# A change to a kernel

A Trainium2 kernel in Tile. Each change is traced through the code before it is run; then its result is given, and at the end why.

## The inputs

From the reference program:

~~~python
D_MODEL = 1024
BATCH = 1
SEQ = 512
DEPTH = 2
DEC_BATCH = 8
DEC_SEQ = 4
PAST_LEN = 1024
PAGE_SIZE = 128
N_MIXERS = 2
N_HGRN = (DEPTH + 1) // 2
N_DSA = DEPTH // 2
MEM_WIDTH = D_MODEL // 4
TOK_WIDTH = D_MODEL - MEM_WIDTH
MEM_HEADS = 4
MEM_HD = MEM_WIDTH // MEM_HEADS
N_MEM = 256
HGRN_DK = 128
HGRN_HEADS = TOK_WIDTH // HGRN_DK
HGRN_CHUNK = 32
HEAD_DIM = 128
N_Q_HEADS = TOK_WIDTH // HEAD_DIM
N_KV_HEADS = 2
IDX_HEADS = 8
IDX_DIM = 64
TOPK_MAX = 256
Q_BLOCK = 128
ROPE_THETA = 10000.0
D_FF = 2816
CONV_W = 3
EPS = 1e-6
HGRN_COLS = 4 * TOK_WIDTH + MEM_WIDTH
DSA_SIZES = (N_Q_HEADS * HEAD_DIM, N_KV_HEADS * HEAD_DIM, N_KV_HEADS * HEAD_DIM,
             IDX_HEADS * IDX_DIM, IDX_DIM, IDX_HEADS)
DSA_COLS = sum(DSA_SIZES) + MEM_WIDTH
kernel_name = 'hgrn2_dsa_memory_hybrid_step'
~~~

The reference program's inputs, by name, type and shape:

~~~text
x_prompt: float32 [1, 512, 1024]
x_sample: float32 [8, 4, 1024]
cache_k: float32 [1, 80, 128, 2, 128]
cache_v: float32 [1, 80, 128, 2, 128]
cache_idx_k: float32 [1, 80, 128, 64]
cache_mem_k: float32 [2, 8, 256, 4, 64]
cache_mem_v: float32 [2, 8, 256, 4, 64]
state_hgrn: float32 [1, 8, 6, 128, 128]
state_ffn_conv: float32 [2, 8, 2, 2816]
page_table: int32 [8, 8]
mem_prompt: float32 [1, 256, 1024]
norm_mix: float32 [2, 1024]
norm_ffn: float32 [2, 1024]
w_in_hgrn: float32 [1, 1024, 3328]
hgrn_lb_logits: float32 [2, 768]
hgrn_out_norm: float32 [1, 128]
w_in_dsa: float32 [1, 1024, 2120]
dsa_q_norm: float32 [1, 128]
dsa_k_norm: float32 [1, 128]
idx_k_norm: float32 [1, 64]
w_mem_kv: float32 [2, 1024, 512]
mem_q_norm: float32 [2, 64]
mem_k_norm: float32 [2, 64]
w_out: float32 [2, 1024, 1024]
w_ffn_gate: float32 [2, 1024, 2816]
w_ffn_up: float32 [2, 1024, 2816]
ffn_conv_w: float32 [2, 3, 2816]
ffn_conv_b: float32 [2, 2816]
w_ffn_down: float32 [2, 2816, 1024]
~~~

## The kernel

This version passes the check below. Parts that the changes do not touch are left out, as marked.

~~~python
import numpy as np
from contextlib import ExitStack
import concourse.bass as bass
import concourse.tile as tile
from concourse import mybir
F32 = mybir.dt.float32
F32R = mybir.dt.float32r
BF16 = mybir.dt.bfloat16
I32 = mybir.dt.int32
AF = mybir.ActivationFunctionType
ALU = mybir.AluOpType
AX = mybir.AxisListType
D = 1024
NS, NP = 32, 512
NT = NS + NP
HT = NT // 2
# ... lines 17 to 21 left out
TOK = 768
# ... lines 23 to 28 left out
class Pack:
    def __init__(self):
        self.parts, self.at, self.n = [], {}, 0
    def add(self, name, a):
        a = np.asarray(a)
        a = a.reshape(a.shape[0], -1)
        if a.shape[0] < 128:
            a = np.concatenate([a, np.zeros((128 - a.shape[0], a.shape[1]), a.dtype)])
        self.at[name] = (self.n, a.shape[1])
        self.parts.append(a)
        self.n += a.shape[1]
    def array(self):
        return np.ascontiguousarray(np.concatenate(self.parts, 1))
def feat(v):
    v = np.asarray(v)
    return np.moveaxis(v.reshape(v.shape[:-1] + (-1, 128)), -1, 0)
def unit_fm(w):
    return [w.reshape(8, 128, 128).transpose(1, 0, 2).reshape(128, 1024)]
def unit_tm(w, kt):
    n = w.shape[1]
    return [a.transpose(1, 0, 2).reshape(128, 1024) for a in w.reshape(8 // kt, kt, 128, n)]
def units_down(w, half):
    b = [w[(half * HF + f) * 128:(half * HF + f + 1) * 128, d * 128:(d + 1) * 128]
         for d in range(8) for f in range(HF)]
    return [np.stack(b[i:i + 8], 1).reshape(128, 1024) for i in range(0, len(b), 8)]
IQ_PERM = np.concatenate([np.concatenate([np.arange(32) + 64 * (2 * j + e) + 32 * half
                                          for half in range(2) for e in range(2)]) for j in range(4)])
def weight_units(i, order):
    cols = lambda w, a, n=128: w[:, a:a + n]
    wh, wd = i["w_in_hgrn"][0], i["w_in_dsa"][0]
    ik = np.concatenate([wd[:, 1792:1864], np.zeros((D, 56), wd.dtype)], 1)
    wiq = wd[:, 1280:1792][:, IQ_PERM]
    make = {
# ... lines 62 to 68 stand in the diff
        "ik": lambda: unit_fm(ik),
        "iq": lambda j: unit_fm(cols(wiq, 128 * j)),
        "dtm": lambda c: unit_tm(cols(wd, c, 256), 4),
        "dfm": lambda c: unit_fm(cols(wd, c)),
        "mq": lambda l: unit_tm(cols((wh, wd)[l], (4 * TOK, 1864)[l], 256), 4),
    }
    return np.stack([u for name, *args in order for u in make[name](*args)])
def params(i):
    p = Pack()
    p.add("g_mix", feat(i["norm_mix"]))
    p.add("g_mq", np.concatenate([np.asarray(i["mem_q_norm"])] * 2, 1).T)
    p.add("lbl", feat(i["hgrn_lb_logits"]))
    p.add("g_out", feat(i["hgrn_out_norm"]))
    p.add("g_ffn", feat(i["norm_ffn"]))
# ... lines 83 to 85 left out
    rep = lambda a: np.broadcast_to(np.asarray(a).reshape(1, -1), (128, np.asarray(a).size))
# ... lines 87 to 96 left out
def constants():
# ... lines 98 to 107 left out
    c.add("nbias", nb.reshape(32, 4, 8).transpose(1, 0, 2).reshape(128, 8))
# ... lines 109 to 127 left out
    c.add("steps", np.broadcast_to(steps.reshape(1, -1), (128, steps.size)).view(f))
# ... lines 129 to 131 left out
    m = np.ones((128, NT), f)
    m[:, 0:NS:TS] = 0
    m[:, NS::32] = 0
    tb.append(m)
    pos = positions()
    co, si = angles(64, pos)
    tb.append(np.concatenate([co, co], 1).T)
    tb.append(np.concatenate([si, -si], 1).T)
    co, si = angles(32, pos)
    tb.append(np.concatenate([co] * 4, 1).T)
    tb.append(np.concatenate([si, si, -si, -si], 1).T)
    tables = np.ascontiguousarray(np.stack(tb, 1))
    tp = np.zeros((128, 5), f)
    for j in range(4):
        tp[:, j] = 128 * j + np.arange(128)
    tp[:, 4] = PAST + np.arange(128) % 4
    co, si = angles(64, tp.reshape(-1))
    co, si = co.reshape(128, 5, 64), si.reshape(128, 5, 64)
    ci, sj = angles(32, tp.reshape(-1))
    ci, sj = ci.reshape(128, 5, 32), sj.reshape(128, 5, 32)
    ttab = np.zeros((128, 2, NT), f)
    q, i = np.concatenate([co, si], 2), np.concatenate([ci, sj], 2)
# ... lines 154 to 159 stand in the diff
    LAT = dict(pe=0.2, act=0.14, dve=0.13, pool=0.1)
    ROOM = dict(s=55, m=16, row=4, b=4)
    def __init__(self, plan=None):
        self.plan = plan
        self.uses, self.demand, self.pool, self.born, self.dies, self.held = {}, {}, {}, {}, {}, {}
        self.left, self.live = {}, dict.fromkeys(self.ROOM, 0)
        self.banks = [0.0] * self.ROOM["b"]
        self.t = dict(pe=0.0, dve=0.0, act=0.0, pool=0.0, sp=0.0, dma=0.0)
        self.ready, self.read, self.floor, self.rings = {}, {}, {}, {}
        self.gen = None
        self.table, self.psum, self.mine = None, set(), {}
        self.strict = 2
    def alloc(self, tag, name, tensor):
# ... lines 173 to 181 left out
        if self.plan is not None:
# ... lines 183 to 187 left out
    def use(self, names):
        for n in names:
            if n in self.pool:
# ... lines 191 to 193 left out
                if n in self.left:
                    self.left[n] -= 1
                    if self.left[n] == 0:
                        self.live[tag] -= 1
                        if tag == "b":
                            self.banks.append(self.read.get(tensor, 0.0))
    def holds(self):
        ev = {}
        for name, (key, step) in self.born.items():
            d = self.dies.get(name)
            ev.setdefault(key, []).append((step, d[1] if d and d[0] == key else None))
        out = {}
        for key, tiles in ev.items():
            last = max(max(a, b or 0) for a, b in tiles)
            live = [sum(a <= n and (b is None or b > n) for a, b in tiles) for n in range(last + 1)]
            peak = [sum(a <= n and (b is None or b >= n) for a, b in tiles) for n in range(last + 1)]
            out[key] = [(max(peak[n + 1:], default=live[n]) - live[n], live[n] - live[last], live[n]) for n in range(last + 1)]
        return out
    def takes(self, x, ahead):
        h = self.plan.held.get(x.key, [(0, 0, 0)])
        return h[min(x.steps + ahead, len(h) - 1)][0]
    def safe(self, gens, g=None):
        if not self.plan.held:
            self.plan.held = self.plan.holds()
        free = self.ROOM["s"] - self.live["s"] - (g is None)
        if g is not None:
# ... lines 220 to 222 left out
        for x in gens:
            n = x.steps + (x is g)
            h = self.plan.held.get(x.key)
            if h and n < len(h) and (n or g is not None and x.pri <= g.pri and self.strict > 1):
                todo.append((h[n][0] + sum(self.takes(y, y is g) for y in x.on), h[n][1]))
# ... lines 228 to 232 left out
    def room(self, g, gens):
        if self.plan is None:
            return 0.0
        d = self.plan.demand.get((g.key, g.steps + 1))
        if d is None:
            return 0.0
        if any(d[t] and self.live[t] + d[t] > self.ROOM[t] for t in d):
            return 1e9
        if self.strict > 0 and d["s"]:
            if self.live["s"] + d["s"] > self.ROOM["s"] - (g.margin if g.steps <= 1 and self.strict > 1 else 0) or not self.safe(gens, g):
# ... lines 243 to 245 left out
    def ring(self, tag, n, name):
# ... lines 247 to 249 left out
        r.append(name)
    def free(self, tag, n):
# ... lines 252 to 254 left out
        return max(self.read.get(r[-n], 0.0), self.ready.get(r[-n], 0.0))
    def go(self, eng, cost, ins, outs):
        s = self.t[eng]
        for n in ins:
            s = max(s, self.ready.get(n, 0.0))
        for n in outs:
            s = max(s, self.floor.get(n, 0.0))
        if eng == "dve":
            for n in outs:
# ... lines 264 to 268 left out
        for n in outs:
            self.ready[n] = e
            if eng == "dve":
                self.mine[n] = e
        if self.gen is not None:
            self.gen.t = max(self.gen.t, e)
class Engine:
    def __init__(self, eng, name, model, cost):
        self._e, self._n, self._m, self._c = eng, name, model, cost
    def __getattr__(self, name):
        f = getattr(self._e, name)
        def call(*args, **kw):
            aps = [(k, v) for k, v in [*enumerate(args), *kw.items()] if isinstance(v, bass.AP)]
            out_keys = ("out", "accum_out") if "out" in kw else (0, "accum_out")
            outs = [v.tensor.name for k, v in aps if k in out_keys]
            ins = [v.tensor.name for k, v in aps if k not in out_keys]
            self._c(self._n, self._m, name, args, kw, ins, outs)
            self._m.use(ins + outs)
# ... lines 287 to 293 left out
def cost(eng, model, name, args, kw, ins, outs):
    out = args[0] if args else kw["out"]
    n = size(out)
    if name in ("dma_start", "indirect_dma_start"):
        m = model
        at = m.t["pe"] if eng != "sp" or outs[0] not in m.floor else 0.0
        m.t[eng] = t = max(m.t[eng], at, m.floor.get(outs[0], 0.0)) + (1.1 if name[0] == "i" else 0.06)
        m.t["dma"] = max(m.t["dma"], t) + n * out.shape[0] * 4 / 200e3
        m.ready[outs[0]] = m.t["dma"] + 2.0
        if m.gen is not None:
# ... lines 304 to 308 left out
    psum = any(v.tensor.name in model.psum for v in aps)
# ... lines 310 to 327 left out
    elif eng == "act":
        c = 0.051 + n * 0.8333 / 1000 + (0 if psum else 0.043) + (0.093 * columns if n > 1 else 0)
        func = args[2]
        table = {AF.Exp: 1, AF.Ln: 1, AF.Silu: 2, AF.Tanh: 2}.get(func, model.table)
        if table != model.table:
            c += 1.3
            model.table = table
# ... lines 335 to 340 left out
    model.go(eng, c, ins, outs)
class Gen:
    def __init__(self, it, after, key, pri, margin):
        self.it, self.after, self.key, self.pri, self.margin = it, after, key, pri, margin
        self.t, self.need, self.done, self.steps, self.on = 0.0, [], False, 0, []
class Pump:
    def __init__(self, model):
        self.m, self.gens, self.dv, self.names = model, [], [], {}
    def make(self, it, after=None, pri=0, margin=0):
        name = (self.m.gen.key + "_" if self.m.gen else "") + it.__name__
        self.names[name] = n = self.names.get(name, 0) + 1
        return Gen(it, after, f"{name}{n}", pri, margin)
    def add(self, it, after=None, pri=5, margin=0):
        g = self.make(it, after, pri, margin)
        self.gens.append(g)
        self.gens.sort(key=lambda g: g.pri)
        return g
    def add_dve(self, it):
        g = self.make(it)
        self.dv.append(g)
        return g
    def ready(self, g):
        if g.after is not None and not g.after.done:
            return 1e9
        t = self.m.room(g, self.gens)
        if g.need is None:
            t = max(t, g.t)
        else:
            for n in g.need:
# ... lines 370 to 372 left out
                else:
                    t = max(t, self.m.ready.get(n.tensor.name, 1e9))
        return t
    def step(self, g, q):
# ... lines 377 to 380 left out
        except StopIteration:
            g.done = True
            q.remove(g)
        self.m.gen = None
    def ahead(self):
        while self.dv and self.m.t["dve"] <= self.m.t["pe"] + 1.0:
            self.step(self.dv[0], self.dv)
    def one(self):
        now = self.m.t["pe"] + 0.05
        for g in self.gens:
            if self.ready(g) <= now:
                self.step(g, self.gens)
                return True
        return False
    def next(self):
        return min([self.ready(g) for g in self.gens], default=1e9)
    def run(self, *need):
        while True:
            self.ahead()
            while self.one():
                self.ahead()
            t = max([self.m.floor.get(n.tensor.name, 0.0) if n.tensor.name[0] == "a" else
                     self.m.ready.get(n.tensor.name, 0.0) for n in need], default=0.0)
# ... lines 404 to 409 left out
    def idle(self):
        r = self.next()
        while r >= 1e9 and self.m.strict and not self.dv:
            self.m.strict -= 1
            r = self.next()
        found = r < 1e9 or bool(self.dv)
        if found:
            if self.dv and self.m.t["dve"] < r:
                self.step(self.dv[0], self.dv)
            else:
                self.m.t["pe"] = max(self.m.t["pe"], r)
                self.one()
        self.m.strict = 2
        return found
    def finish(self, g):
        while not g.done:
            self.ahead()
            if not self.one():
                assert self.idle(), self.state()
    def state(self):
        return "stuck", self.m.live, [(g.key, g.steps) for g in self.gens], sorted(
            n for n, k in self.m.left.items() if k and n[:2] != "m_")
    def space(self, tag):
        m = self.m
        while m.plan is not None and (m.live[tag] >= m.ROOM[tag] - (m.MAIN if tag == "s" else 0) or
                                      tag == "s" and not m.safe(self.gens)):
            self.ahead()
            if not self.one() and not self.idle():
                assert m.live[tag] < m.ROOM[tag], self.state()
                break
    def drain(self):
        while self.gens:
            self.finish(self.gens[0])
def program(ctx, tc, a, pat, cat_, order, plan):
    nc = tc.nc
    PSUM = bass.MemoryType.PSUM
    model = Model(plan)
    V, S, T = (Engine(e, n, model, cost) for e, n in ((nc.vector, "dve"), (nc.scalar, "act"), (nc.tensor, "pe")))
    G, Q = Engine(nc.gpsimd, "pool", model, cost), Engine(nc.sync, "sp", model, cost)
    cp = ctx.enter_context(tc.tile_pool(name="cp", bufs=1))
# ... lines 450 to 456 left out
    pump = Pump(model)
    uid = {}
    def nm(p):
        p = f"{p}_{model.gen.key}_" if model.gen else p + "_"
        uid[p] = n = uid.get(p, 0) + 1
        return f"{p}{n}"
    def take(tag, pool, shape, dt, name):
        if model.gen is None:
            pump.space(tag)
        name = nm(name)
        t = pool.tile(shape, dt, tag=tag, name=name)
        model.alloc(tag, name, t.tensor.name)
        return t
    def slot(dt=F32, name="s"):
        return take("s", sp, [128, NT], dt, name)
# ... lines 472 to 477 left out
    def acc(name="a"):
        t = pa.tile([128, 2, 512], F32, tag="a", name=nm(name))
        model.ring("a", 2, t.tensor.name)
        model.psum.add(t.tensor.name)
# ... lines 482 to 486 left out
    def pair():
        return slot(F32R, "hi"), slot(F32R, "lo")
    def halves(t):
        return t.rearrange("p (h n) -> p h n", h=2)
# ... lines 491 to 504 left out
    class Weights:
# ... lines 506 to 509 left out
        def ahead(self, loads):
            while self.loaded < min(loads, NUNITS):
                r = wp.tile([128, 1024], F32, tag="raw", bufs=3, name=nm("raw"))
                model.floor[r.tensor.name] = 0.0
                model.ring("raw", 3, r.tensor.name)
                Q.dma_start(r, a["w"][self.loaded])
                self.raw[self.loaded] = r
                self.loaded += 1
        def _cut(self):
            u = self.cut
            self.ahead(u + 1)
            raw = self.raw.pop(u)
            hi = wp.tile([128, 1024], F32R, tag="hi", name=nm("whi"))
            lo = wp.tile([128, 1024], F32R, tag="lo", name=nm("wlo"))
            model.ring("hi", 3, hi.tensor.name)
            model.ring("lo", 3, lo.tensor.name)
# ... lines 526 to 531 left out
            self.ahead(self.cut + 3)
        def next(self):
            u = self.used
            self.used += 1
            while self.cut < min(u + (3 if u else 1), NUNITS):
# ... lines 537 to 539 left out
    def want(*name):
        order.append(name)
    def mm3(out, wh, wl, xh, xl, first, last):
        for n, (w, x) in enumerate(((wh, xh), (wh, xl), (wl, xh))):
            T.matmul(out, x, w, start=first and n == 0, stop=last and n == 2, skip_group_check=True)
    def proj_fm(blocks, xs, ks=None):
        ac = acc()
        ks = ks if ks is not None else range(len(xs))
        for n, k in enumerate(ks):
            xh, xl = xs[k]
            wh, wl = blocks(k)
            pump.run(ac, xh, xl, wh, wl)
            first, last = n == 0, n == len(xs) - 1
            for i, (w, x) in enumerate(((wh, xh), (wh, xl), (wl, xh))):
                for h in range(2):
                    T.matmul(ac[:, h, :HT], w, x[:, h * HT:(h + 1) * HT],
                             start=first and i == 0, stop=last and i == 2, skip_group_check=True)
        return ac[:, :, :HT]
    def fm(*name, xs, ks=None):
# ... lines 559 to 565 stand in the diff
            hi, lo = W.next()
# ... lines 567 to 573 stand in the diff
                    for i, (w, x) in enumerate(((hi, xh), (hi, xl), (lo, xh))):
                        for h in range(2):
                            T.matmul(ac[:, h, :HT], w[:, sl], x[:, h * HT:(h + 1) * HT],
                                     start=u == 0 and k == 0 and i == 0, stop=u == 1 and k == 3 and i == 2,
                                     skip_group_check=True)
        return [ac[:, :, :HT] for ac in acs]
    def proj_tm(*name, xs):
        want(*name)
        a0, a1 = acc(), acc()
        outs = [a0[:, 0, 0:256], a0[:, 0, 256:512], a0[:, 1, 0:256], a0[:, 1, 256:512], a1[:, 0, 0:256]]
        for u in range(2):
            hi, lo = W.next()
            for j in range(5):
                for k in range(4):
                    xh, xl = xs[4 * u + k]
                    sl = slice(k * 256, (k + 1) * 256)
                    if k % 2 == 0:
                        pump.run(outs[j], xh, xl, hi, lo)
                    mm3(outs[j], hi[:, sl], lo[:, sl], tok(xh, j), tok(xl, j),
                        u == 0 and k == 0 and j % 2 == 0, u == 1 and k == 3)
        return outs
    def scale_rows(p, r):
        if model.t["act"] < model.t["dve"]:
# ... lines 597 to 599 left out
    def split(src, parts=None, sl=slice(0, NT)):
        hi, lo = parts or pair()
        S.activation(hi[:, sl], src, AF.Copy)
        V.tensor_sub(lo[:, sl], src, hi[:, sl].bitcast(F32))
        return hi, lo
    def split2(src, parts, sl):
        hi, lo = parts
        S.activation(hi[:, sl], src, AF.Copy)
        yield [hi]
        V.tensor_sub(lo[:, sl], src, hi[:, sl].bitcast(F32))
    def rsqrt(v, out=None, p=128):
        n = v.shape[1]
        i, t = small(n, I32)[:p], small(n)[:p]
        y = out if out is not None else small(n)[:p]
        V.tensor_scalar(i, v.bitcast(I32), 1, None, op0=ALU.logical_shift_right)
        V.tensor_scalar(y.bitcast(I32), i, -1.0, MAGIC, op0=ALU.mult, op1=ALU.add)
        V.tensor_scalar(v, v, -0.5, None, op0=ALU.mult)
        for _ in range(3):
# ... lines 618 to 625 left out
    X = [cp.tile([128, NT], F32, name=f"x{d}") for d in range(8)]
    class Norm:
        def __init__(self, gain):
            self.gain, self.h, self.a = gain, [], slot(name="sqa")
        def add(self, d):
            g = self.gain[:, d:d + 1]
            hi, lo = pair()
            q = self.a if d == 0 else slot(name="sq")
            if d == 7:
                S.activation(q, X[d], AF.Square)
            S.activation(hi, X[d], AF.Copy, scale=g)
            V.scalar_tensor_tensor(lo, X[d], g, hi.bitcast(F32), op0=ALU.mult, op1=ALU.subtract)
            self.h.append((hi, lo))
            if d < 7:
                S.activation(q, X[d], AF.Square)
            if d:
                (V if d == 7 else G).tensor_add(self.a, self.a, q)
        def finish(self):
            self.rs = cp.tile([128, 5], F32, name=nm("rs"))
            self.rb = slot(name="rb")
            return pump.add(self._finish())
        def _finish(self):
# ... lines 648 to 651 left out
            rs = rms(st[:, 0:5], D, self.rs)
            yield [rs]
            b0, b1 = bank("rb"), bank("rb")
# ... lines 655 to 657 left out
            S.activation(self.rb[:, NS:], b0, AF.Copy)
            S.activation(self.rb[:, 0:NS], b1[:, :NS], AF.Copy)
    def scaled(ac, rb):
        t = slot(name="sc")
        V.tensor_mul(halves(t), ac, halves(rb))
        return t
    def mem_load(raw):
        t = slot(name="mem")
        S.dma_start(v3(t[:, :512], 2, 256), a["memT"][:, 2 * len(raw):2 * len(raw) + 2, :])
        raw.append(t)
    def mem_kv(l, raw):
        while len(raw) < 2:
            mem_load(raw)
        want("mkv", l)
        ac = acc("mkv")
        for u in range(4):
            if len(raw) < min(u + 3, 4):
                mem_load(raw)
            pump.run(raw[u])
            xh, xl = split(raw[u][:, :512], sl=slice(0, 512))
            hi, lo = W.next()
            for m in range(2):
                for k in range(2):
                    sl = slice(512 * k, 512 * k + 512)
                    ms = slice(256 * k + 128 * m, 256 * k + 128 * m + 128)
                    pump.run(ac, xh, xl, hi, lo)
                    mm3(ac[:, m, :], hi[:, sl], lo[:, sl], xh[:, ms], xl[:, ms], u == 0 and k == 0, u == 3 and k == 1)
# ... lines 685 to 689 left out
        def rest():
            yield [sq]
            ss = small(8)
            V.tensor_reduce(ss, v3(sq[:, :512], 8, 64), axis=AX.X, op=ALU.add)
# ... lines 694 to 706 left out
        return kt, mv, pump.add(rest())
    def mem_q(l, j, ac):
        q, sq = slot(name="mq"), slot(name="mqs")
        S.activation(halves(q), ac, AF.Copy, scale=pc("g_mq")[:, l:l + 1])
        S.activation(halves(sq), ac, AF.Square)
# ... lines 712 to 718 left out
    def row_scale(v, nh, n, rs, out):
        rb = rs.unsqueeze(2).to_broadcast([128, 5, nh])
        V.tensor_mul(v3(v, 5, nh), v3(v, 5, nh), rb)
        V.tensor_mul(v3(v, 5, nh), v3(v, 5, nh), rb)
        V.tensor_scalar(v, v, 1.0 / n, EPS, op0=ALU.mult, op1=ALU.add)
        rsqrt(v, out)
        V.tensor_mul(v3(out, 5, nh), v3(out, 5, nh), rb)
    def mem_samples(l, qs, norm, info):
# ... lines 727 to 731 left out
        yield [ss, norm.rs]
        row_scale(ss, 4, 64, norm.rs, rq)
        V.tensor_scalar(rs, rq, 0.125, None, op0=ALU.mult)
        info["rs"] = rs
# ... lines 736 to 742 left out
        for j in range(2):
# ... lines 744 to 746 left out
            for e in range(2):
                pr = slice(64 * e, 64 * e + 64)
                V.tensor_mul(zv[pr, :, 2 * j + e, :], v3(qs[j][0][pr, 0:NS], NB, TS),
                             v3(bb[pr, 32 * j:32 * j + 32], NB, TS))
            qz.append(z)
        kvs = [sample_kv(l, b) for b in range(4)]
        o = slot(name="mo")
        for g in range(2):
# ... lines 755 to 763 left out
            V.tensor_reduce(mx, sb[:, :256], axis=AX.X, op=ALU.max)
# ... lines 765 to 785 left out
        info["o"] = o
    def mem_prompts(l, qs, kt, mv, cat, info, after, pri):
        def prompt(j, tp):
            yield [lambda: "rs" in info]
            rs = info["rs"]
            pts = []
            for e in range(2):
                h, pr = 2 * j + e, slice(64 * e, 64 * e + 64)
# ... lines 794 to 799 left out
                V.tensor_reduce(mx, v3(sb, 2, 256), axis=AX.X, op=ALU.max)
# ... lines 801 to 819 left out
                pts.append(pt)
            yield pts
            ob = bank("mo")
            for e in range(2):
                h, pr = 2 * j + e, slice(64 * e, 64 * e + 64)
# ... lines 825 to 827 left out
            if cat[6 + j] is None:
                cat[6 + j] = pair()
            yield from split2(ob[:, 0:256], cat[6 + j], slice(NS + 256 * tp, NS + 256 * tp + 256))
        def join():
            yield [lambda: "o" in info and cat[6] and cat[7]]
            o = info["o"]
# ... lines 834 to 836 left out
                for j in range(2):
                    T.transpose(ot[:, 256 * j + 128 * g:256 * j + 128 * g + 128], o[:, 256 * g + 128 * j:256 * g + 128 * j + 128], ident)
            for j in range(2):
                hi, lo = cat[6 + j]
                for e in range(2):
                    pr = slice(64 * e, 64 * e + 64)
                    src = ot[pr, 256 * j:256 * j + 256].rearrange("p (g b h t) -> p g b h t", g=2, b=4, h=8)[:, :, :, 2 * j + e, :]
                    d = lambda t: t[pr, 0:NS].rearrange("p (g b t) -> p g b t", g=2, b=4)
                    S.activation(d(hi), src, AF.Copy)
                    yield [hi]
                    V.tensor_sub(d(lo), src, d(hi).bitcast(F32))
        return [pump.add(prompt(j, tp), after=after, pri=pri) for j in range(2) for tp in range(2)] + [pump.add(join(), pri=pri)]
    def sample_kv(l, b):
        k, v = slot(name="ck"), slot(name="cv")
# ... lines 851 to 861 stand in the diff
        S.dma_start(cst[:, :NF * 16], a["cst"][l])
        SE = 514
        h = norm_in.h
        fin = norm_in.finish()
        rb = norm_in.rb
        for half in range(2):
            h2 = []
            for i in range(HF):
                f = half * HF + i
                ac = fm("gate", l, f, xs=h)
                up = None
                if not fin.done:
                    up = fm("up", l, f, xs=h)
                    pump.finish(fin)
# ... lines 876 to 879 left out
                V.tensor_mul(ext[:, 2:242], ac[:, 0, NS:HT], rb[:, NS:HT])
                V.tensor_mul(ext[:, 242:514], ac[:, 1, :], rb[:, HT:])
                V.tensor_mul(es[:, :, 2:6], v3(ac[:, 0, 0:NS], NB, TS), v3(rb[:, 0:NS], NB, TS))
# ... lines 883 to 889 left out
                S.activation(c, c, AF.Silu)
                u = scaled(up if up is not None else fm("up", l, f, xs=h), rb)
                V.tensor_mul(u[:, NS:], u[:, NS:], c[:, 0:512])
                V.tensor_mul(v3(u[:, 0:NS], NB, TS), v3(u[:, 0:NS], NB, TS), csamp(c))
                h2.append(split(u))
            want("down", l, half)
            cur = [None, 8]
            def blocks(_):
# ... lines 898 to 902 left out
            for d in range(8):
                ac = proj_fm(blocks, h2)
                V.tensor_add(halves(X[d]), ac, halves(X[d]))
                if half == 1:
                    if each is not None:
                        each(d)
                    if norm is not None:
                        norm.add(d)
                    else:
                        Q.dma_start(a["yT"][:, d, :], X[d])
# ... lines 913 to 915 left out
    def lower_bound():
        l0, l1 = v3(pc("lbl"), 2, 6)[:, 0, :], v3(pc("lbl"), 2, 6)[:, 1, :]
        m, e0, e1 = (small(6) for _ in range(3))
# ... lines 919 to 930 left out
    def hgrn_head(hd, q, f, lb, m, vt, ons):
# ... lines 932 to 935 left out
        S.activation(f, f, AF.Tanh, scale=0.5)
        S.activation(q, q, AF.Silu)
# ... lines 938 to 943 left out
        V.tensor_tensor_scan(b, m, f, 0.0, op0=ALU.mult, op1=ALU.add)
# ... lines 945 to 950 left out
        S.activation(kd, b, AF.Exp, scale=-1.0)
# ... lines 952 to 959 left out
        yield [lambda: len(vts) > hd // 2]
        ss = small(5)
        o = slot(name="o")
        state = [None]
        st = {}
        def front(blk):
            cols = slice(NS + 128 * blk, NS + 128 * blk + 128)
            sb = bank("sc")
            T.matmul(sb[:, 0:128], kd[:, cols], q[:, cols], start=True, stop=True, skip_group_check=True)
            T.transpose(sb[:, 128:256], k[:, cols], ident)
# ... lines 970 to 979 left out
        def middle(blk):
# ... lines 981 to 987 left out
            for c in range(4):
                n = 4 * blk + c
                s1 = ns[:, 128 * c:128 * c + 128]
                states.append(state[0])
                if state[0] is None:
                    V.tensor_copy(s1, ub[:, 0:128])
                else:
                    V.scalar_tensor_tensor(s1, state[0], e[:, NS + 32 * n + 31:NS + 32 * n + 32],
                                           ub[:, 128 * c:128 * c + 128], op0=ALU.mult, op1=ALU.add)
                state[0] = s1
            st[blk] = sc, ns, states
        def back(blk):
# ... lines 1000 to 1002 left out
            for c in range(4):
                if states[c] is not None:
# ... lines 1005 to 1010 left out
        def samples():
# ... lines 1012 to 1015 left out
            for g in range(2):
# ... lines 1017 to 1020 left out
                s0s.append(s0)
# ... lines 1022 to 1028 left out
            for g in range(2):
                yield [kt, vm, s0s[g]]
                ub = bank("u")
                pr = slice(32 * g, 32 * g + 32)
# ... lines 1033 to 1035 left out
                for b4 in range(4):
                    bi = 4 * g + b4
                    sl = slice(128 * b4, 128 * b4 + 128)
# ... lines 1039 to 1050 left out
        sg = pump.add(samples(), pri=1)
        if model.gen:
            model.gen.on.append(sg)
# ... lines 1054 to 1064 left out
        G.dma_start(a["st_p"][hd], state[0])
        yield [lambda: sg.done, ss]
# ... lines 1067 to 1070 left out
        on = ons[hd] = slot(name="on")
# ... lines 1072 to 1077 left out
    def key_rope(k, gain, tabs, rs, nh, d, t1):
# ... lines 1079 to 1087 left out
        for i in range(n):
            c4 = tabs[i][:, 0:hf].unsqueeze(1).to_broadcast([128, nh, hf])
            s4 = tabs[i][:, hf:].unsqueeze(1).to_broadcast([128, nh, hf])
            for sl, other in ((slice(0, hf), slice(hf, d)), (slice(hf, d), slice(0, hf))):
# ... lines 1092 to 1098 left out
    def rope_fm(ac, cos, sin, gain=None):
        out, t2 = slot(name="rq"), slot(name="t2")
        c, s = halves(cos), halves(sin)
        lo, hi = slice(0, 64), slice(64, 128)
        if gain is None:
            V.tensor_mul(halves(out), ac, c)
            V.tensor_mul(halves(t2)[lo], ac[hi], s[hi])
            V.tensor_mul(halves(t2)[hi], ac[lo], s[lo])
        else:
            k = dict(op0=ALU.mult, op1=ALU.mult)
            V.scalar_tensor_tensor(halves(out), ac, gain, c, **k)
            V.scalar_tensor_tensor(halves(t2)[lo], ac[hi], gain[hi], s[hi], **k)
            V.scalar_tensor_tensor(halves(t2)[hi], ac[lo], gain[lo], s[lo], **k)
# ... lines 1112 to 1119 left out
    W.ahead(1)
    for d in range(8):
        if d == 4:
            W.ahead(2)
        Q.dma_start(X[d], a["xT"][:, d, :])
    Q.dma_start(C[:, :e2], a["consts"][:, :e2])
    W.ahead(4)
    Q.dma_start(P[:, e1:], a["params"][:, e1:])
    Q.dma_start(C[:, e2:], a["consts"][:, e2:])
    norm = Norm(gmix[:, 0, :])
    h = norm.h
    mq = fm2("mq", 0, xs=h, before=norm.add)
    fin = norm.finish()
    mq = [mem_q(0, j, ac) for j, ac in enumerate(mq)]
    lb = lower_bound()
    pads = []
    for e in range(2):
# ... lines 1137 to 1141 left out
        pads.append((scs, scS, qd,
                     bass.AP(tensor=qd.tensor, offset=qd.offset, ap=[qd.ap[0], [36, NB], [1, TS]])))
    m = table(0)
    rb = norm.rb
    cat = [None] * 8
    def token_major(outs):
        row = []
        if not fin.done:
            pump.finish(fin)
        for j, ac in enumerate(outs):
            if j % 2 == 0:
                row.append(slot(name="v"))
            S.activation(row[-1][:, 256 * (j % 2):256 * (j % 2) + 256], ac, AF.Copy, scale=norm.rs[:, j:j + 1])
# ... lines 1155 to 1169 stand in the diff
            pump.finish(fin)
            f, q = scaled(f, rb), scaled(q, rb)
        else:
            f = scaled(f, rb)
            q = scaled(fm("hfm", 128 * hd, xs=h), rb)
# ... lines 1175 to 1194 stand in the diff
    S.dma_start(ptb, bass.AP(tensor=pt_ap.tensor, offset=pt_ap.offset, ap=[[0, 128], [1, 64]]))
    iidx = cp.tile([128, 32], I32, name="iidx")
    p4 = v3(ptb, 32, 2)
    for e in range(2):
        pr = slice(64 * e, 64 * e + 64)
        V.tensor_scalar(iidx[pr], p4[pr, :, e], 64.0, cc("iota64")[pr], op0=ALU.mult, op1=ALU.add)
    ptv = cp.tile([128, 8], I32, name="ptv")
    for s in range(8):
        S.dma_start(ptv[16 * s:16 * s + 16, :], bass.AP(tensor=pt_ap.tensor, offset=pt_ap.offset + s, ap=[[0, 16], [8, 8]]))
    vidx = cp.tile([128, 4, 8], I32, name="vidx")
    V.tensor_scalar(vidx[:, 0, :], ptv, 64.0, cc("iota16"), op0=ALU.mult, op1=ALU.add)
    for i in range(1, 4):
        V.tensor_scalar(vidx[:, i, :], vidx[:, 0, :], float(i), None, op0=ALU.add)
# ... lines 1208 to 1215 left out
    def index_gathers(b):
# ... lines 1217 to 1219 left out
        ckT.append(t)
    ffn(0, norm, n1, index_gathers)
    norm = n1
    h = norm.h
    fin = norm.finish()
    tt = [slot(name="tt") for _ in range(2)]
    for i, t in enumerate(tt):
# ... lines 1227 to 1230 left out
    cat = [None] * 8
    info, done, memraw = {}, {}, []
    finished = lambda *names: all(n in done and done[n].done for n in names)
# ... lines 1234 to 1240 left out
    def index_keys():
# ... lines 1242 to 1252 left out
        V.tensor_reduce(ss, v3(sq[:, :320], 5, 64), axis=AX.X, op=ALU.add)
        rs = rms(ss, 64)
        yield [rs]
        yield from key_rope(ikv, pc("g_ik"), itab, rs, 1, 64, ikr)
# ... lines 1257 to 1272 left out
    def index_prompt():
# ... lines 1274 to 1276 left out
        for i in range(len(jobs) + 2):
# ... lines 1278 to 1284 left out
            if i >= 2:
# ... lines 1286 to 1295 left out
                if hh == 7:
                    V.tensor_add(sc[:, n - 128:n], sc[:, n - 128:n], cc("cbias"))
                    pump.add_dve(choose_prompt(tq))
# ... lines 1299 to 1306 left out
    def choose_prompt(tq):
        n = 128 * (tq + 1)
        sc = isc[tq]
        yield from choose(sc[:, :n], 128)
# ... lines 1311 to 1315 left out
    def index_sample():
        yield [iqs, ikn, *ckT, lambda: finished("index_keys")]
        rows = []
        for g in range(2):
# ... lines 1320 to 1322 left out
            pr = lambda b4: slice(32 * b4, 32 * b4 + 32)
            q = lambda b4: iqs[:, 32 * (4 * g + b4):32 * (4 * g + b4) + 32]
            for e in range(2):
                b = bank("de")
                hf = slice(64 * e, 64 * e + 64)
# ... lines 1328 to 1335 left out
            rows.append(R)
            yield []
        yield [*rows]
        b = bank("is")
# ... lines 1340 to 1347 left out
        sgen.append(pump.add(choose_sample(sc, junk, y, 256), pri=0))
    def choose_sample(sc, junk, y, k):
        ints, f = small(8, I32), small(12)
        rej, base, cand = ints[:, 0:1], ints[:, 1:2], ints[:, 2:5]
        sg, init, dig, thr = (f[:, i:i + 1] for i in range(4))
# ... lines 1353 to 1360 left out
        V.tensor_scalar(sg, neg[:, 0:1], -2.0, 1.0, op0=ALU.mult, op1=ALU.add)
        V.tensor_scalar(init, neg[:, 0:1], -(NEWK + 1 - 2 * k) / 4, -k / 4, op0=ALU.mult, op1=ALU.add)
        V.tensor_scalar(y, sc, sg, None, op0=ALU.mult)
# ... lines 1364 to 1380 left out
        V.tensor_mul(thr, base.bitcast(F32), sg)
# ... lines 1382 to 1394 left out
        for i, sl in enumerate((slice(0, 256), slice(256, SEG))):
            V.tensor_tensor_scan(junk[:, sl], ones.to_broadcast([128, sl.stop - sl.start]), y[:, sl], off[:, i:i + 1],
                                 op0=ALU.mult, op1=ALU.add)
        V.scalar_tensor_tensor(junk, junk, 0.0, y, op0=ALU.is_gt, op1=ALU.mult)
        V.scalar_tensor_tensor(junk, sc, thr, junk, op0=ALU.is_lt, op1=ALU.add)
        for s in range(4):
            p = slice(32 * s, 32 * s + 32)
            V.tensor_scalar(sbias[:, 256 * s:256 * s + 256], junk[p, 0:256], NEG, None, op0=ALU.mult)
            V.tensor_scalar(sbias[:, 1024 + 8 * s:1032 + 8 * s], junk[p, 256:], NEG, None, op0=ALU.mult)
    def keys():
        yield kraw
        ss = small(10)
        for i, t in enumerate(kraw):
# ... lines 1408 to 1411 left out
            V.tensor_reduce(ss[:, 4 * i:4 * i + 2 * n], v3(sq[:, :256 * n], 2 * n, 128), axis=AX.X, op=ALU.add)
# ... lines 1413 to 1415 left out
        for i, t in enumerate(kraw):
            n = 2 if i < 2 else 1
            yield from key_rope(v3(t[:, :256 * n], n, 256), pc("g_k"), qtab[2 * i:2 * i + n], rs[:, 4 * i:4 * i + 2 * n], 2, 128, kr[i])
# ... lines 1419 to 1435 left out
    def query_scale():
        yield [lambda: finished(*range(6))]
        yield [qss]
        row_scale(qss, 6, 128, norm.rs, rq)
# ... lines 1440 to 1443 left out
        for hd in range(6):
            T.transpose(b[:, 32 * hd:32 * hd + 32], rq[0:NS, 24 + hd:25 + hd].to_broadcast([NS, 128]), ident[0:NS, 0:NS])
        for hd in range(6):
# ... lines 1447 to 1449 left out
    def sample_scores():
        def load(n):
            ts = []
            for b4 in range(4):
# ... lines 1454 to 1456 left out
                ts.append(t)
            return ts
        ks = load(0)
        for n in range(8):
            yield []
            nx = load(n + 1) if n < 7 else None
            yield [*ks, lambda: finished("query_scale"), qS]
            sb = bank("ss")[:, 0:256]
            for kv in range(2):
                for b4 in range(4):
                    T.matmul(sb[32 * b4:32 * b4 + 32], qv[:, 4 * (n // 4) + b4, kv, :],
                             v3(ks[b4][:, :512], 2, 2, 128)[:, :, kv, :], start=kv == 0, stop=kv == 1,
                             skip_group_check=True)
            S.activation(srows[n // 4][:, 256 * (n % 4):256 * (n % 4) + 256], sb, AF.Copy)
            ks = nx
# ... lines 1472 to 1479 left out
    def prompt_attn(hd):
        g = hd // 3
        yield [rqs, *kT, lambda: finished("keys"), lambda: finished("query_scale")]
        for tq in range(4):
# ... lines 1484 to 1509 left out
            S.activation(outs[hd][:, NS + 128 * tq:NS + 128 * tq + 128], ob[:, 0:128], AF.Copy)
    def sample_attn(g, ready):
        p = srows[g]
        mx, su, nb, ri = small(3), small(1), small(1), small(1)
        yield [lambda: sgen and sgen[0].done, sbias, p, lambda: finished("scores")]
        for i in range(3):
            sl = slice(512 * i, min(512 * i + 512, NEWK))
# ... lines 1517 to 1521 left out
        V.tensor_reduce(nb, mx, axis=AX.X, op=ALU.max)
        V.tensor_scalar(nb, nb, -(128 ** -0.5), None, op0=ALU.mult)
        yield [nb]
        S.activation(p, p, AF.Exp, bias=nb, scale=128 ** -0.5, accum_out=su)
# ... lines 1526 to 1530 left out
        for j in range(2):
# ... lines 1532 to 1537 left out
            pts.append(t)
# ... lines 1539 to 1544 left out
        ready.extend([pts, pn])
    def sample_values(g, ready):
        yield [lambda: finished("scores") and len(vtok) == 3]
        def load(n):
            ts = []
            for b4 in range(4):
                t = slot(name="cv")
                gather(t[:, :512], a["cv"], vidx[:, n, 4 * g + b4:4 * g + b4 + 1])
                ts.append(t)
# ... lines 1554 to 1556 left out
        for n in range(4):
            yield []
            nx = load(n + 1) if n < 3 else None
            yield [lambda: bool(ready), *vs]
            pts, pn = ready
# ... lines 1562 to 1582 left out
        for hd in range(6):
            kv, r = hd // 3, hd % 3
            src = ot[:, 128 * kv:128 * kv + 128].rearrange("p (b r) -> p b r", b=4)[:, :, 12 * kv + 4 * r:12 * kv + 4 * r + 4]
            S.activation(v3(outs[hd][:, 16 * g:16 * g + 16], 4, 4), src, AF.Copy)
    def joined(hd):
        yield [lambda: finished(f"prompt{hd}", "values0", "values1"), outs[hd]]
        cat[hd] = pair()
        yield from split2(outs[hd], cat[hd], slice(0, NT))
    for part in ORDER:
        if part == "index":
            cosI, sinI = table(3), table(4)
            ac = fm("ik", xs=h)
            iq0 = fm("iq", 0, xs=h)
            pump.finish(fin)
            ikw = scaled(ac, norm.rb)
            V.tensor_mul(cosI, cosI, norm.rb)
            V.tensor_mul(sinI, sinI, norm.rb)
# ... lines 1600 to 1603 left out
            done["index_keys"] = pump.add(index_keys(), pri=0)
            iq = [rope_fm(iq0, cosI, sinI)] + [rope_fm(fm("iq", j, xs=h), cosI, sinI) for j in range(1, 4)]
# ... lines 1606 to 1617 left out
            pump.add(index_prompt(), after=done["index_keys"], pri=1)
            pump.add(index_sample(), pri=1)
        elif part == "k":
            kraw.extend(token_major(proj_tm("dtm", 768, xs=h)))
            kr = [slot(name="kr") for _ in range(3)]
            kT = [slot(name="kT") for _ in range(2)]
            done["keys"] = pump.add(keys(), pri=2)
        elif part == "q":
            hd = len(qT)
            if hd == 0:
                cosF, sinF = table(1), table(2)
            ac = fm("dfm", 128 * hd, xs=h)
            s = slot(name="qsq")
            S.activation(halves(s), ac, AF.Square)
            qT.append(rope_fm(ac, cosF, sinF, pc("g_q")))
            done[hd] = pump.add(query_squares(hd, s), pri=2)
            if hd == 5:
                qS = slot(name="qS")
                qv = v3(qS[:, :512], NB, 2, 32)
                done["query_scale"] = pump.add(query_scale(), pri=2)
                eb = cp.tile([NS, 256], BF16, name="eb")
                ex = slot(name="ex")
                S.dma_start(ex[0:NS, :256], a["expand"])
                V.tensor_copy(eb, ex[0:NS, :256])
# ... lines 1642 to 1648 stand in the diff
                r = []
                x = pump.add(sample_attn(g, r), pri=3)
# ... lines 1651 to 1657 stand in the diff
                Q.dma_start(a["v_p"][256 * i:256 * i + 256].rearrange("(j p) c -> p j c", p=128), v3(vtok[i][:, :512], 2, 256))
            Q.dma_start(a["v_s"], vtok[2][0:NS, :256])
        elif part == "mq":
            mq = [mem_q(1, j, ac) for j, ac in enumerate(fm2("mq", 1, xs=h))]
# ... lines 1662 to 1674 stand in the diff
class Traced(Exception):
    pass
OUTS = dict(yT=(128, 8, NT), st_p=(6, 128, 128), st_s=(6, 128, NB, 128), k_p=(512, 256), v_p=(512, 256),
            ik_p=(512, 64), k_s=(32, 256), v_s=(32, 256), ik_s=(32, 64), mem_k=(2, 256, 256), mem_v=(2, 256, 256),
            conv=(128, 2, NF, 18))
def kernel(**inputs):
    import concourse.bacc as _bacc
    from concourse.bass_utils import run_bass_kernel_spmd as _run
    i = {n: np.asarray(v) for n, v in inputs.items()}
    p = params(i)
    c, tables, ttab, expand = constants()
    cont = np.ascontiguousarray
    x = np.concatenate([i["x_sample"].reshape(NS, D), i["x_prompt"].reshape(NP, D)])
    npool = i["cache_k"].shape[1]
    arrays = dict(
        xT=cont(x.T.reshape(8, 128, NT).transpose(1, 0, 2)),
        memT=cont(i["mem_prompt"][0].T.reshape(8, 128, 256).transpose(1, 0, 2)),
        params=p.array(), consts=c.array(), tables=tables, ttab=ttab, expand=expand,
        hst=cont(i["state_hgrn"][0].transpose(1, 2, 0, 3)),
        cmkT=cont(i["cache_mem_k"].reshape(2, NB, 256, 2, 128).transpose(0, 1, 4, 3, 2).reshape(2, NB, 128, 512)),
        cmv=cont(i["cache_mem_v"].reshape(2, NB, 256, 256)),
        cikT=cont(i["cache_idx_k"][0].transpose(0, 2, 1).reshape(npool * 64, 128)),
        ckT=cont(i["cache_k"][0].transpose(0, 3, 2, 1).reshape(npool * 128, 256)),
        cv=cont(i["cache_v"][0].reshape(npool * 64, 512)),
        pt=cont(i["page_table"].reshape(1, 64)),
        cst=cont(i["state_ffn_conv"].reshape(DEPTH, NB, 2, NF, 128).transpose(0, 4, 3, 1, 2).reshape(DEPTH, 128, NF * 16)),
    )
    plan = None
    for real in (False, True):
        nc = _bacc.Bacc("TRN2", target_bir_lowering=False, num_devices=1)
        aps = {n: nc.dram_tensor(n, v.shape, mybir.dt.from_np(v.dtype), kind="ExternalInput").ap()
               for n, v in arrays.items()}
        aps["w"] = nc.dram_tensor("w", (NUNITS, 128, 1024), F32, kind="ExternalInput").ap()
        aps.update({n: nc.dram_tensor(n, s, F32, kind="ExternalOutput").ap() for n, s in OUTS.items()})
# ... lines 1709 to 1719 left out
    y = g["yT"].transpose(1, 0, 2).reshape(D, NT).T
    cv = g["conv"].transpose(1, 3, 2, 0).reshape(2, 18, FF)
    cvs = cv[:, 2:].reshape(2, NB, 2, FF)
    return (cont(y[NS:].reshape(1, NP, D)), cont(y[:NS].reshape(NB, TS, D)),
            g["st_p"].reshape(1, 1, 6, 128, 128), cont(g["st_s"].transpose(2, 0, 1, 3).reshape(1, NB, 6, 128, 128)),
            g["k_p"].reshape(1, 1, NP, 2, 128), g["v_p"].reshape(1, 1, NP, 2, 128), g["ik_p"].reshape(1, 1, NP, 64),
            g["k_s"].reshape(1, NB, TS, 2, 128), g["v_s"].reshape(1, NB, TS, 2, 128), g["ik_s"].reshape(1, NB, TS, 64),
            g["mem_k"].reshape(2, 1, 256, 4, 64), g["mem_v"].reshape(2, 1, 256, 4, 64),
            cont(cv[:, None, 0:2]), cont(cvs))
~~~

## The check

Each version is built for the chip and then run in the instruction-level simulator with its race detector on. The run must end, and the outputs must be finite and agree with the reference within bounds. A version can fail by a data race, a semaphore race, a deadlock, NaN or inf, wrong values, a read of memory that it has not written, or a refusal by the build. The simulator fills memory that was never written with NaN and refuses most reads of bytes that still belong to an earlier tile. Tile gives a tile its slot at its first write; tiles of one tag take their slots in the order in which the code first writes them, while other ready work may be reordered; a deadlock over slots is found when the kernel is built.

## Change 1, to the kernel above

~~~diff
--- before.py
+++ after.py
@@ -62,7 +62,7 @@
         "mkv": lambda l: unit_tm(i["w_mem_kv"][l], 2),
         "hfm": lambda c: unit_fm(cols(wh, c)),
         "hi": lambda j: unit_tm(cols(wh, 2 * TOK + 256 * j, 256), 4),
-        "out": lambda l, d: unit_fm(cols(i["w_out"][l], 128 * d)),
+        "out": lambda l, d: unit_tm(cols(i["w_out"][l], 128 * d, 256).reshape(8, 128, 256)[LAST].reshape(D, 256), 4),
         "gate": lambda l, f: unit_fm(cols(i["w_ffn_gate"][l], 128 * f)),
         "up": lambda l, f: unit_fm(cols(i["w_ffn_up"][l], 128 * f)),
         "down": lambda l, half: units_down(i["w_ffn_down"][l], half),
@@ -154,6 +154,8 @@
     ttab[:, 0, :512] = q[:, :4].reshape(128, 512)
     ttab[:, 1, :448] = np.concatenate([q[:, 4], i.reshape(128, 320)], 1)
     return c, tables, ttab, expand
+LAST = [6, 7, 0, 1, 2, 3, 4, 5]
+MIX = "0 1 hi 2 hi 3 4 hi 5 mem g g g g g g".split()
 ORDER = "index q q q q q q k v attn mq mkv".split()
 NUNITS = 199
 class Model:
@@ -559,7 +561,7 @@
         want(*name)
         hi, lo = W.next()
         return proj_fm(lambda k: (hi[:, k * 128:(k + 1) * 128], lo[:, k * 128:(k + 1) * 128]), xs, ks)
-    def fm2(*name, xs, before=None):
+    def fm2(*name, xs, before=None, ks=range(8)):
         want(*name)
         acs = acc(), acc()
         for u in range(2):
@@ -567,7 +569,7 @@
             for k in range(4):
                 if before:
                     before(4 * u + k)
-                xh, xl = xs[4 * u + k]
+                xh, xl = xs[ks[4 * u + k]]
                 for c, ac in enumerate(acs):
                     sl = slice(256 * k + 128 * c, 256 * k + 128 * c + 128)
                     pump.run(ac, xh, xl, hi, lo)
@@ -851,11 +853,15 @@
         Q.dma_start(k[:, :512], a["cmkT"][l, b])
         Q.dma_start(v3(v[:, :512], 2, 256), a["cmv"][l, b].rearrange("(m p) c -> p m c", p=128))
         return k, v
-    def out_proj(l, cat, norm):
-        for d in range(8):
-            ac = fm("out", l, d, xs=cat, ks=[6, 7, 0, 1, 2, 3, 4, 5])
-            V.tensor_add(halves(X[d]), ac, halves(X[d]))
-            norm.add(d)
+    def cat_ready(writers, k):
+        for g in writers[k]:
+            pump.finish(g)
+    def out_proj(l, cat, writers, norm):
+        for d in range(0, 8, 2):
+            acs = fm2("out", l, d, xs=cat, before=lambda n: cat_ready(writers, LAST[n]), ks=LAST)
+            for c, ac in enumerate(acs):
+                V.tensor_add(halves(X[d + c]), ac, halves(X[d + c]))
+                norm.add(d + c)
     def ffn(l, norm_in, norm, each=None):
         cs = v3(slot(name="cs")[:, :NF * 18], NF, 18)
         cst = slot(name="cst")
@@ -1155,15 +1161,29 @@
         return row
     info = {}
     pump.add(mem_samples(0, mq, norm, info), pri=0)
-    vts, ons, gens = [], {}, []
-    for hd in (0, 1, "hi", 2, "hi", 3, 4, "hi", 5, "mem"):
-        if hd == "hi":
+    def gate(hd, sg):
+        yield [sg]
+        S.activation(sg, sg, AF.Silu)
+        yield [sg, lambda: gens[hd].done]
+        yield [ons[hd]]
+        V.tensor_mul(sg, sg, ons[hd])
+        cat[hd] = pair()
+        yield [sg]
+        yield from split2(sg, cat[hd], slice(0, NT))
+    vts, ons, gens, gates = [], {}, [], []
+    for part in MIX:
+        if part == "hi":
             vts.append(token_major(proj_tm("hi", len(vts), xs=h)))
             continue
-        if hd == "mem":
+        if part == "mem":
             kt0, mv0, r0 = mem_kv(0, [])
             mg = mem_prompts(0, mq, kt0, mv0, cat, info, r0, 6)
             continue
+        if part == "g":
+            hd = len(gates)
+            gates.append(pump.add(gate(hd, scaled(fm("hfm", 3 * TOK + 128 * hd, xs=h), rb)), pri=3))
+            continue
+        hd = int(part)
         f = fm("hfm", TOK + 128 * hd, xs=h)
         if hd == 0:
             q = fm("hfm", 128 * hd, xs=h)
@@ -1175,20 +1195,8 @@
         if hd >= 3:
             pump.finish(gens[hd - 3])
         gens.append(pump.add(hgrn_head(hd, q, f, lb, m, lambda n: vts[n], ons), after=gens[hd - 2] if hd >= 2 else None, pri=2, margin=8))
-    def gate(hd, sg):
-        yield [sg]
-        S.activation(sg, sg, AF.Silu)
-        yield [sg, lambda: gens[hd].done]
-        yield [ons[hd]]
-        V.tensor_mul(sg, sg, ons[hd])
-        cat[hd] = pair()
-        yield [sg]
-        yield from split2(sg, cat[hd], slice(0, NT))
-    gg = [pump.add(gate(hd, scaled(fm("hfm", 3 * TOK + 128 * hd, xs=h), rb)), pri=3) for hd in range(6)]
-    for g in (*mg, *gg):
-        pump.finish(g)
     norm = Norm(gffn[:, 0, :])
-    out_proj(0, cat, norm)
+    out_proj(0, cat, [*([g] for g in gates), [mg[0], mg[1], mg[4]], mg[2:5]], norm)
     n1 = Norm(gmix[:, 1, :])
     ptb = cp.tile([128, 64], I32, name="ptb")
     pt_ap = a["pt"]
@@ -1642,7 +1650,7 @@
                 srows = [row(name="sr") for _ in range(2)]
                 done["scores"] = pump.add(sample_scores(), pri=3)
         elif part == "attn":
-            outs = [slot(name="ct") for _ in range(6)]
+            outs, writers = [slot(name="ct") for _ in range(6)], []
             for hd in range(6):
                 done[f"prompt{hd}"] = pump.add(prompt_attn(hd), pri=4)
             for g in range(2):
@@ -1651,7 +1659,7 @@
                 done[f"values{g}"] = pump.add(sample_values(g, r), pri=3)
                 done[f"values{g}"].on.append(x)
             for hd in range(6):
-                pump.add(joined(hd), pri=4)
+                writers.append([pump.add(joined(hd), pri=4)])
         elif part == "v":
             vtok.extend(token_major(proj_tm("dtm", 1024, xs=h)))
             for i in range(2):
@@ -1662,13 +1670,12 @@
             pump.add(mem_samples(1, mq, norm, info), pri=3)
         elif part == "mkv":
             kt1, mv1, r1 = mem_kv(1, memraw)
-            mem_prompts(1, mq, kt1, mv1, cat, info, r1, 5)
+            mg = mem_prompts(1, mq, kt1, mv1, cat, info, r1, 5)
         elif part == "mem":
             mem_load(memraw)
-    pump.drain()
     W.sub = V
     norm = Norm(gffn[:, 1, :])
-    out_proj(1, cat, norm)
+    out_proj(1, cat, [*writers, [mg[0], mg[1], mg[4]], mg[2:5]], norm)
     ffn(1, norm, None)
     assert W.used == NUNITS
     return model
~~~

### Trace

1. The diff, hunk by hunk.
- `"out"`: `unit_fm` of 128 columns becomes `unit_tm` of 256 columns, row blocks permuted by `LAST`, `kt` 4.
- `LAST`, `MIX`: module constants.
- `fm2`: new `ks`; reads `xs[ks[4 * u + k]]`; two `acc()` tiles, tag "a".
- `cat_ready`, `out_proj`: four `fm2` calls, with `pump.finish` of writer generators inside the open accumulation.
- Layer 0 loop: `gate` moves up, "g" parts add it; the `pump.finish` of `mg`, `gg` goes.
- "attn", "mkv": collect `writers`, `mg`.
- `pump.drain()` goes before `W.sub = V`, `Norm(...)` and `out_proj(1, ...)`.

2. Does the unit count hold? Before: 8 calls of one unit. After: `unit_tm` reshapes to `(8 // kt, kt, 128, n)`, 2 units, and `fm2` calls `W.next()` for `u` in 0, 1; 4 calls give 8. `NUNITS = 199` and `assert W.used == NUNITS` stay valid. The `want` order is unchanged up to `out`: the six gate `fm` calls followed "mem" before and follow it in `MIX`.

3. Do weights meet the right `cat` block? `cols(w, 128 * d, 256)` for d = 0, 2, 4, 6 gives columns 0:256, 256:512, 512:768, 768:1024. After `[LAST]`, row block n holds original block `LAST[n]`. Unit u is `[128, 4, 256]` flattened, so columns `256 * k + 128 * c` hold block `4u + k`, output half c, which is `sl`. n = 0: block 6 with `cat[6]`; n = 2: block 0 with `cat[0]`; n = 7: block 5 with `cat[5]`. Half c is output rows `128 * (d + c)`, added to `X[d + c]`. `norm.add` runs 0 to 7 in order. `LAST` is a module name read at call time. Values agree.

4. Who writes `cat[k]` before its first read? `before(n)` runs ahead of `xs[ks[n]]`. `mem_prompts` returns prompt(0,0), (0,1), (1,0), (1,1), join as `mg[0..4]`. `cat[6]` is written by `mg[0]` (columns 32:288), `mg[1]` (288:544) and join (0:32): list `[mg[0], mg[1], mg[4]]`. `cat[7]` by `mg[2:5]`. Index 6 and 7 of the writers list are these, indices 0 to 5 are `gates` or `joined`, each ending in `split2(..., slice(0, NT))`. `pump.finish` loops `while not g.done`, so every write is traced before the matmul that reads it. `cat` is the same list object throughout each layer. For d = 2, 4, 6 the finishes return at once.

5. The closures of the moved `gate`. It names `gens` and `ons`, bound on the next line before any call. `hd` is its parameter. In the loop `hd = len(gates)` rebinds the outer `hd` only after head 5 is added, and `hgrn_head` takes `hd` as an argument. `hd = int(part)` keeps the comparisons numeric.

6. PSUM flags. `start=u == 0 and k == 0 and i == 0` for each h: `ac[:, h, :HT]` is 272 fp32 in bank h of a `[128, 2, 512]` tile, 2 KiB per h, so each of four banks gets exactly one start. The Trainium skill, "PSUM — Partial Sum Buffer", states that such a start clears written-bits over its own bank only. Generators now run between the accumulating matmuls; their printed PSUM use is `bank(...)`, separately allocated tiles, and live tiles do not share a bank. The groups stay intact.

7. Can tag "a" deadlock? `model.ring("a", 2, ...)` indicates two slots, and `fm2` holds both. Layer 0: the previous tiles are gate 4 and 5, each released by `scaled` on VectorE, traced before `pump.add`. At d = 2 the new pair waits for the two `tensor_add` of d = 0, which depend on matmuls already traced. Layer 1: the previous tile is `acc("mkv")`; the lines 685 to 689, which read it, and 694 to 706 are left out. If `rest()` read it late, the wait still closes: prompts carry `after=r1`, and n = 0 finishes `mg[0]` before the first write to `acs`, which is when the slot is given. No printed generator calls `acc`, so nothing asks for a third slot while the pair is open.

8. Tag "s" room, layer 0. `Norm.__init__` now takes "sqa" before the generators finish. Its slot is given at the first write, in `norm.add(0)`, after all eight `before` calls of d = 0. By then gates, heads (`gens[hd].done`), prompts and join are done, so real pressure at `norm.add` matches the old code: 16 `cat` slots plus growing pairs, up to 16 more, plus `sq`, inside `ROOM["s"] = 55`. In the model "sqa" counts one early: `take` calls `pump.space`, which pumps generators until `m.safe`. The cost is one counted slot while generators finish; `idle` lowers `strict` when nothing is ready. `MAIN` and parts of `safe` are left out.

9. What did `pump.drain()` wait for, and is it still covered? `joined(hd)` waits for `prompt{hd}`, `values0`, `values1`. `prompt_attn` waits for "keys" and "query_scale", which waits for the six `query_squares`. `sample_values` waits for "scores" and `bool(ready)`, set by the last line of `sample_attn`, which waits for `sgen[0].done`, hence `index_sample` and "index_keys". join waits for `"o" in info`, the last line of `mem_samples`. The waits of `prompt_attn` on `choose_prompt` lie in lines 1484 to 1509, left out; `drain` finished only `self.gens`, and `ahead()` and `idle()` still step `dv`. By n = 7 of d = 0 every printed producer has emitted its work; leftover generators only need a final step, which later `pump.run` calls supply.

10. The rebinding of `norm`. With `drain` gone, `norm = Norm(gffn[:, 1, :])` executes while generators are pending. `mem_samples` takes `norm` as a parameter and is safe. `query_scale` reads the enclosing name: `row_scale(qss, 6, 128, norm.rs, rq)`. The new `Norm` has no `rs` until `finish()`, so a late step would raise during tracing. Has it run by then? It is added at the sixth "q", priority 2, needing only `query_squares` and `qss`. Then follow "k", "v" (120 matmuls each, 20 `pump.run`), "mq" and "mkv", with the model clock advancing tens of microseconds, and each `pump.run` steps every ready generator. Only `room` returning 1e9 could hold it across all of these. In the plan-free pass `room` returns 0; in the real pass priority 0 and 1 work drains meanwhile. The read most probably precedes the rebinding, though no line forces it.

11. `W.sub = V` now precedes the remaining attention work. By its name it selects the engine for the weight subtraction in `_cut`, lines left out; SBUF operands are legal on VectorE. Weight tiles: unit 0's `hi`, `lo` stay held during the finishes, and no printed generator calls `W.next()`, so the three-deep ring has no competing writer. VectorE traces the first of those cuts before the finishes; it needs earlier matmuls and loads.

12. Weighing. Layout, flags, counts and writer lists close on printed lines. Two possibilities remain, neither certain: `query_scale` stepping after `norm` is rebound, which would stop the build, and a stuck model over "s" slots from the early "sqa". The riskiest new access is the matmul read of `cat[LAST[n]]` without the drain, closed by `before=lambda n: cat_ready(writers, LAST[n])`. The version is expected to pass.

Verdict before the run: it passes the check (chance of passing: 77 in 100).

### Result

The version passed the check.

## Why change 1 passed

A near version read memory that it had not written, or went out of bounds:

~~~text
RuntimeError: Attempt to read data for sbuf tensor hi_prompt1_1_3509 (id: 457) accessed memory that's potentially conflicting with
  - on_hgrn_head2_1_1520 (line 469, 
~~~

From that version to this one:

~~~diff
--- before.py
+++ after.py
@@ -854,12 +854,10 @@
         Q.dma_start(v3(v[:, :512], 2, 256), a["cmv"][l, b].rearrange("(m p) c -> p m c", p=128))
         return k, v
-    def cat_ready(cat, k):
-        while cat[k] is None or any(x.tensor.name not in model.ready for x in cat[k]):
-            pump.ahead()
-            if not pump.one():
-                assert pump.idle(), pump.state()
-    def out_proj(l, cat, norm):
+    def cat_ready(writers, k):
+        for g in writers[k]:
+            pump.finish(g)
+    def out_proj(l, cat, writers, norm):
         for d in range(0, 8, 2):
-            acs = fm2("out", l, d, xs=cat, before=lambda n: cat_ready(cat, LAST[n]), ks=LAST)
+            acs = fm2("out", l, d, xs=cat, before=lambda n: cat_ready(writers, LAST[n]), ks=LAST)
             for c, ac in enumerate(acs):
                 V.tensor_add(halves(X[d + c]), ac, halves(X[d + c]))
@@ -1180,5 +1178,5 @@
         if part == "mem":
             kt0, mv0, r0 = mem_kv(0, [])
-            mem_prompts(0, mq, kt0, mv0, cat, info, r0, 6)
+            mg = mem_prompts(0, mq, kt0, mv0, cat, info, r0, 6)
             continue
         if part == "g":
@@ -1199,5 +1197,5 @@
         gens.append(pump.add(hgrn_head(hd, q, f, lb, m, lambda n: vts[n], ons), after=gens[hd - 2] if hd >= 2 else None, pri=2, margin=8))
     norm = Norm(gffn[:, 0, :])
-    out_proj(0, cat, norm)
+    out_proj(0, cat, [*([g] for g in gates), [mg[0], mg[1], mg[4]], mg[2:5]], norm)
     n1 = Norm(gmix[:, 1, :])
     ptb = cp.tile([128, 64], I32, name="ptb")
@@ -1653,5 +1651,5 @@
                 done["scores"] = pump.add(sample_scores(), pri=3)
         elif part == "attn":
-            outs = [slot(name="ct") for _ in range(6)]
+            outs, writers = [slot(name="ct") for _ in range(6)], []
             for hd in range(6):
                 done[f"prompt{hd}"] = pump.add(prompt_attn(hd), pri=4)
@@ -1662,5 +1660,5 @@
                 done[f"values{g}"].on.append(x)
             for hd in range(6):
-                pump.add(joined(hd), pri=4)
+                writers.append([pump.add(joined(hd), pri=4)])
         elif part == "v":
             vtok.extend(token_major(proj_tm("dtm", 1024, xs=h)))
@@ -1673,11 +1671,10 @@
         elif part == "mkv":
             kt1, mv1, r1 = mem_kv(1, memraw)
-            mem_prompts(1, mq, kt1, mv1, cat, info, r1, 5)
+            mg = mem_prompts(1, mq, kt1, mv1, cat, info, r1, 5)
         elif part == "mem":
             mem_load(memraw)
-    pump.drain()
     W.sub = V
     norm = Norm(gffn[:, 1, :])
-    out_proj(1, cat, norm)
+    out_proj(1, cat, [*writers, [mg[0], mg[1], mg[4]], mg[2:5]], norm)
     ffn(1, norm, None)
     assert W.used == NUNITS
~~~

The change starts the output matmuls before the generators that write `cat` have been finished, so a read could be traced ahead of a write. The rule comes from the code and the message, not from a skill page: every column of `cat[k]` must be written in trace order before its first read.

`cat[6]` has three writers: two `prompt` generators (columns 32:288 and 288:544) and `join` (0:32). `fm2` reads 0:272 and 272:544. `for g in writers[k]: pump.finish(g)`, given `[mg[0], mg[1], mg[4]]` and `mg[2:5]`, traces all three first. In the kernel before the change, `for g in (*mg, *gg): pump.finish(g)` did this job for layer 0 and `pump.drain()` for layer 1; the near version still had the drain.

The near version waited only until both names of the pair were in `model.ready`. `go` sets that entry at any write, so one `split2` over 256 columns satisfies it. The message names `hi_prompt1_1_3509`, the `hi` tile that the first `prompt` of layer 0 allocates, so `cat[6]`, read at n = 0. The other tile, `on_hgrn_head2_1_1520`, is the `on` of the second head and held that slot earlier. The message names neither the reader nor the columns. The reader is likely one of the first `out` matmuls: h = 0 if columns 0:32 were unwritten, h = 1 if 288:544 were.

On a chip. No chip run of this version is shown, and a pass in the simulator leaves that open.

The trace in hindsight. Step 4 decided it: it listed the three writers of `cat[6]` by columns, named those of `cat[7]` as `mg[2:5]`, and tied them to `pump.finish`.

The completed build settles both doubts of step 12 for this trace: `query_scale` did not fail on the rebound `norm`, and the model did not stick over "s" slots. No printed line forces the first, and step 10 argued it from estimated model time. Steps 7, 8, 9 and 11 rested partly on left-out lines: the readers of `acc("mkv")`, `MAIN` and `safe`, the waits in `prompt_attn`, and the use of `W.sub`.

To carry over. When a blanket finish before a consumer is replaced by a wait per tile, list every generator that writes a slice of that tile and check that the slices cover what is read. A flag set by the first write does not show that the whole tile is written.
